# A change to a kernel

A Trainium2 kernel in raw Bass. Each change is traced through the code before it is run; then its result is given, and at the end why.

## The inputs

From the reference program:

~~~python
D_MODEL = 1024
BATCH = 1
SEQ = 512
DEPTH = 1
HEAD_DIM = 64
SCALE = HEAD_DIM ** -0.5
EPS = 1e-6
NEG = -1e30
DIL_PAIRS = ((128, 1), (512, 4), (2048, 16))
N_DIL_GROUPS = len(DIL_PAIRS)
HEADS_A = 8
WIDTH_A = N_DIL_GROUPS * HEADS_A * HEAD_DIM
OUT_A = HEADS_A * HEAD_DIM
ROT_DIM_A = HEAD_DIM // 4
THETA_PARTIAL = 500000.0
HEADS_B_Q = 8
HEADS_B_KV = 2
WIDTH_B_Q = HEADS_B_Q * HEAD_DIM
WIDTH_B_KV = HEADS_B_KV * HEAD_DIM
OUT_B = WIDTH_B_Q
Q_BLOCK = 128
GRID_W = 64
THETA_AXIAL = 10000.0
N_BRANCHES = 2
IN_COLS = 3 * WIDTH_A + WIDTH_B_Q + 2 * WIDTH_B_KV + N_BRANCHES * D_MODEL
N_EXPERTS = 32
TOP_K = 4
D_FF = 1024
SWIGLU_LIMIT = 7.0
SWIGLU_ALPHA = 1.702
EXPERT_BLOCK = 128
DEPTH_2 = 2
CHUNK = 64
NEG_INF = -1e30
N_BRANCH = 3
BR_WIDTH = 512
SGU_BLOCK = 128
SGU_GROUPS = 8
SGU_GROUP_DIM = BR_WIDTH // SGU_GROUPS
MLA_HEADS = 8
MLA_NOPE = 64
MLA_ROPE = 32
MLA_V = 64
MLA_QK = MLA_NOPE + MLA_ROPE
MLA_Q_RANK = 256
MLA_KV_RANK = 128
ROPE_BASE = 10000.0
def setup_inputs(seed=0):
    out = dict(first_inputs(seed))
    for name, value in second_inputs(seed + 1).items():
        if name != "x":
            out[name + "_2"] = value
    return out
def setup_inputs(seed=0):
    import zlib
    import numpy as np
    out = dict(_drawn_inputs(seed))
    spreads = {}
    factors = {'b_gate': 6.055,
     'kn_a': 4.745,
     'qn_b': 3.036,
     'b_gate_up': 3.193,
     'b_down': 3.562,
     'sgu_ln_b_2': 5.314,
     'mla_q_norm_g_2': 5.081,
     'mla_kv_norm_g_2': 3.425}
    for name, (base, spread) in spreads.items():
        noise = np.random.default_rng([zlib.crc32(name.encode()), seed]).standard_normal(out[name].shape)
        drawn = base * np.exp(spread * noise) if base else spread * noise
        out[name] = __import__('jax').numpy.asarray(drawn.astype(out[name].dtype))
    for name, factor in factors.items():
        out[name] = (out[name] * factor).astype(out[name].dtype)
    return out
~~~

## The kernel

This version passes the check below. Parts that the changes do not touch are left out, as marked.

~~~python
from contextlib import ExitStack
import numpy as np
import concourse.bass as bass
from concourse import mybir
P = 128
S = 512
TT = S // P
D = 1024
E = 64
EPS = 1e-6
NEG = -1e30
ATT_SCALE = E ** -0.5
DILATIONS = ((128, 1), (512, 4), (2048, 16))
GRID_W = 64
NE, TOPK = 32, 4
LIMIT, ALPHA = 7.0, 1.702
BS = 96
LPE = -(-S // BS)
# ... lines 19 to 86 left out
def build(nc, A, out):
    ctx = ExitStack()
    with ctx:
        consts = constant_parts()
        AR = ctx.enter_context(nc.sbuf_tensor("arena", [P, 53200], F32))
# ... lines 92 to 96 left out
        X, HT, W, CON = 0, 4096, 8192, 12288
# ... lines 98 to 128 left out
        names = ("ident_in x0_in x1_in x2_in x3_in x_nat x_done post_in gains_in const_in mask_in grow_in norm_sq norm_ms norm_sd norm_h tr tr_free "
# ... lines 130 to 132 left out
                 "h2_out logit_mm top_rdy top_exp sel_rdy pos_mm addr_rdy listed gathered gmat_rdy table_rdy "
                 "slot_in ch0 ch1 ch2 ch3 ch4 ch5 ch_free xt xt_free gu_rdy gu_out act_g sig_g act_rdy rows_out "
                 "y_rdy rsc_rdy tok_rdy scattered all_out bdown_in comb0 comb1 comb2 comb3 gt_rdy x_out "
# ... lines 136 to 145 left out
        SEM = {n: ctx.enter_context(nc.semaphore(n)) for n in names}
        BASE = 16
        FROM_ZERO = set("gates_out share_in near_out near_in warm gain_mm cleared fill_w ident_in mla_in x0_in x1_in x2_in x3_in x_nat post_in gains_in const_in mask_in grow_in w0_in w1_in wb0_in wb1_in h2_out gb_in gathered slot_in ch0 ch1 ch2 "
# ... lines 149 to 157 left out
        def apart(eng, count):
            if not isinstance(count, int):
                eng.sem_inc(SEM["seen"])
        V, AC, G, PE = nc.vector, nc.scalar, nc.gpsimd, nc.tensor
# ... lines 162 to 245 left out
        def dense_pe(pe, c, k, lhsT, kt, ncols, before=None, moving=None, early=None):
# ... lines 247 to 275 left out
        class Quarters:
# ... lines 277 to 349 left out
            def act(self, act, c, k, f, i, n=512, across=False):
                T, F, w = c.of("T") + k, c.of("F") + f, 256 if across else n // 2
                bank, after, read = ((0, 1, 3), (2, 3, 1), (0, 4, 2), (0, 6, 0))[i]
                act.wait_ge(SEM["part_mm"], up(7 * F + after))
                act.wait_ge(SEM["ev"], up(4 * T - read))
                AC.activation(v(self.parts[i], 2 * w), PS[:, bank, 0:2 * w], ACT.Copy).then_inc(SEM["part_out"], 1)
            def dve(self, dve, c, k, f, i, dst, n=512, across=False):
# ... lines 357 to 363 left out
                bank, after, put = ((1, 2, 1), (2, 5, 3), (None, 6, 4), (3, 7, 4))[i]
                dve.wait_ge(SEM["part_mm"], up(7 * F + after))
# ... lines 366 to 368 left out
            def gated(self, dve, c, i, gates, merged, begun):
                F = c.of("F")
                row, col = ((0, 0), (0, 1), (1, 1), (1, 0))[i]
                bank, after, put = ((1, 2, 1), (2, 5, 3), (None, 6, 4), (3, 7, 4))[i]
                other, to = ((None, 0), (None, 2), (3, 1), (None, 3))[i]
                g, m = (a[:, 2 * row:2 * row + 2, 256 * col:256 * col + 256] for a in (gates, merged))
                dve.wait_ge(SEM["part_mm"], up(7 * F + after))
# ... lines 376 to 1162 left out
        R = SC
# ... lines 1164 to 1172 left out
        ALLR, ALLT, TOK = W + 2640, W + 2640 + LPE * NE, W + 2600
# ... lines 1174 to 1184 left out
        def gather(pool, n):
            pool.wait_ge(SEM["tok_rdy"], up(n))
            apart(pool, n)
            G.indirect_dma_start(out=v(XG, D), out_offset=None, in_=H2D,
                                 in_offset=bass.IndirectOffsetOnAxis(ap=v(TOK, 1).bitcast(U32), axis=0),
                                 bounds_check=S - 1, oob_is_err=False).then_inc(SEM["gathered"], 16)
# ... lines 1191 to 1209 left out
        def router_stage():
# ... lines 1211 to 1247 left out
            def dve_(dve, c):
# ... lines 1249 to 1309 left out
                def rows_of_lists(first, n):
                    nobody, found_, rows_, tokens = (v(o + first, n) for o in (R + 1856, TAB + 1024, ALLR, ALLT))
# ... lines 1312 to 1321 left out
                V.tensor_copy(v(TOK, 1).bitcast(I32), v(ALLT, 1).bitcast(I32)).then_inc(SEM["tok_rdy"], 1)
# ... lines 1323 to 1412 left out
        RSC, BCUR = W + 2561, W + 2564
# ... lines 1414 to 1420 left out
        def expert_stage():
# ... lines 1422 to 1424 left out
            rsc, tok = (v(o, 1).bitcast(I32) for o in (RSC, TOK))
            def column(at, col):
                return AR[:, bass.ds(col + at, 1)].bitcast(I32)
# ... lines 1428 to 1433 left out
            def sp_(sp, c):
# ... lines 1435 to 1452 left out
                sp.wait_ge(SEM["gathered"], 16 * final + 32)
                apart(sp, 16 * final + 32)
            def pe_(pe, c):
# ... lines 1456 to 1459 left out
                def gather_T(n, free=0):
                    pe.wait_ge(SEM["gathered"], 16 * n)
# ... lines 1462 to 1569 left out
                    pe.wait_ge(SEM[f"comb{tt}"], 16)
                    for n in range(2):
                        for k in (2, 3):
                            PE.matmul(PS[:, SUMS[tt] + n], v(DIAG + P * (2 * tt + k - 6), P), v(BIG + 4096 * tt + D * k + 512 * n, 512),
                                      start=(k == 2), stop=False)
                last_rows(0, True)
                last_rows(1, True)
                for tt in (2, 3):
                    two_rows(tt)
                    last_rows(tt, False)
            def act_(act, c):
                act.wait_ge(SEM["first_rdy"], up(1))
                final = last_block(act)
                def copy_T(n):
                    act.wait_ge(SEM["xt"], up(n))
                    apart(act, n)
                    AC.activation(v(XT, D), PS[:, 4:6].rearrange("p a b -> p (a b)"), ACT.Copy).then_inc(SEM["xt_free"], 1)
                copy_T(1)
                act.wait_ge(SEM["gt_mm"], up(1))
                AC.activation(v(GT, S, NE), PS[0:NE, 6], ACT.Copy)
                AC.activation(v(SEL, S, NE, BS), PS[BS:P, 7], ACT.Copy).then_inc(SEM["gt_rdy"], 1)
                with act.Fori(0, final + 1) as j:
                    few = entry(act, FEW, j, 1)
                    def gate(h):
                        act.wait_ge(SEM["act_g"], up(2 * j + h + 1))
                        apart(act, 2 * j + h + 1)
                        AC.activation(v(SG_, 512), v(GS_, 512), ACT.Sigmoid, scale=ALPHA).then_inc(SEM["sig_g"], 1)
                    def rows_ready():
                        act.wait_ge(SEM["ch_free"], up(12 * j + 24))
                        apart(act, 12 * j + 24)
                        act.wait_ge(SEM["rows_out"], up(j))
                        apart(act, j)
                    def rows_of_block(more):
                        for h in range(2):
                            act.wait_ge(SEM["ch_free"], up(12 * j + 16 + 4 * h))
                            apart(act, 12 * j + 16 + 4 * h)
                            last = AC.activation(v(GU_ + 512 * h, 512), PS[:, 4 + h], ACT.Copy)
                            if more:
                                last = AC.activation(v(GV_ + 256 * h, 256), PS[:, 3 - h, 0:256], ACT.Copy)
                            last.then_inc(SEM["gu_out"], 1)
                            gate(h)
                        copy_T(j + 2)
                        rows_ready()
                        AC.activation(v(Y_, 512, HB), PS[0:HB, 6], ACT.Copy)
                        last = AC.activation(v(Y_ + 512, 512, HB), PS[HB:P, 7], ACT.Copy)
                        if more:
                            for g in range(4):
                                last = AC.activation(v(Y_ + 256 * g, 256, QB, HB), PS[QB * g:QB * (g + 1), 7 - g // 2, 0:256], ACT.Copy)
                        last.then_inc(SEM["y_rdy"], 1)
                    with act.If(few > 0):
                        rows_of_block(False)
                    with act.Else():
                        rows_of_block(True)
                    act.wait_ge(SEM["table_rdy"], up(1))
                AC.activation(v(SM + 320, 1), ident[:, 0:1], ACT.Sqrt)
            def dve_(dve, c):
                final = last_block(dve)
                dve.wait_ge(SEM["gathered"], 16)
                V.tensor_copy(tok, column(ALLT, entry(dve, BCOL, 1, LISTS - 1))).then_inc(SEM["tok_rdy"], 1)
                def last_gates():
                    here_last = entry(dve, BCOL, final, LISTS - 1)
                    V.tensor_copy(v(TOKF, 1, BS), column(ALLT, here_last)[0:BS])
                    V.drain()
                    for tt in range(TT):
                        V.tensor_scalar(v(TOKF + 1 + tt, 1, BS), v(TOKF, 1, BS), float(PART), float(-P * PART * tt), ALU.mult, ALU.add)
                    V.drain()
                    dve.wait_ge(SEM["share_in"], 16)
                    for tt in range(TT):
                        last = V.scalar_tensor_tensor(v(SEL + P * tt, P, BS), v(CO["iota_p"], P, BS), v(TOKF + 1 + tt, 1, BS),
                                                      v(SEL + P * tt, P, BS), ALU.is_equal, ALU.mult)
                    last.then_inc(SEM["sel_made"], 1)
                    for i in range(4):
                        V.tensor_scalar(v(DIAG + P * i, P), ident, v(GATES + 8 + 4 * (i // 2) + 2 + i % 2, 1), None, ALU.mult)
                    V.drain().then_inc(SEM["diag_rdy"], 1)
                def block(j, ends):
                    e = entry(dve, BE, j, NE - 1)
                    V.tensor_copy(v(BCUR, 16), dyn(BT + e * 16, 16))
                    if ends:
                        V.drain()
                        last_gates()
# ... lines 1650 to 1660 stand in the diff
                        dve.wait_ge(SEM["gu_rdy"], up(2 * j + h + 1))
                        apart(dve, 2 * j + h + 1)
                        V.tensor_tensor(g, PS[:, 2 * h].rearrange("p (f t) -> p f t", f=4), bias(0), ALU.add)
                        V.drain()
                        V.tensor_scalar(g, g, LIMIT, None, ALU.min).then_inc(SEM["act_g"], 1)
                        V.tensor_tensor(u, PS[:, 2 * h + 1].rearrange("p (f t) -> p f t", f=4), bias(8), ALU.add)
                        V.drain()
                        V.tensor_scalar(u, u, LIMIT, -LIMIT, ALU.min, ALU.max)
                        V.drain()
                        V.scalar_tensor_tensor(v(US_, 512), v(US_, 512), 1.0, v(GS_, 512), ALU.add, ALU.mult)
                        V.drain()
                        dve.wait_ge(SEM["sig_g"], up(2 * j + h + 1))
                        apart(dve, 2 * j + h + 1)
                        V.tensor_tensor(v(AT_ + 512 * h, 512), v(US_, 512), v(SG_, 512), ALU.mult)
                        V.drain().then_inc(SEM["act_rdy"], 1)
                    if not ends:
                        dve.wait_ge(SEM["rows_out"], up(j))
                        apart(dve, j)
                        V.tensor_copy(rsc, column(ALLR, here)).then_inc(SEM["rsc_rdy"], 1)
                with dve.Fori(0, final) as j:
                    block(j, False)
                block(final, True)
            def pool_(pool, c):
                pool.wait_ge(SEM["first_rdy"], up(1))
                G.memset(v(Y_, D, BS), 0.0)
                G.drain()
                final = last_block(pool)
                def next_rows(n):
                    pool.wait_ge(SEM["xt"], up(n - 1))
                    apart(pool, n - 1)
                    gather(pool, n)
                def scatter(n):
                    pool.wait_ge(SEM["y_rdy"], up(n))
                    apart(pool, n)
                    pool.wait_ge(SEM["rsc_rdy"], up(n))
                    apart(pool, n)
                    G.indirect_dma_start(out=YD, out_offset=bass.IndirectOffsetOnAxis(ap=rsc.bitcast(U32), axis=0),
                                         in_=y, in_offset=None,
                                         bounds_check=S * TOPK - 1, oob_is_err=False).then_inc(SEM["scattered"], 16)
                def scatter_over(n):
                    pool.wait_ge(SEM["scattered"], 16 * n)
                    apart(pool, 16 * n)
                    pool.sem_inc(SEM["rows_out"])
                next_rows(2)
                pool.wait_ge(SEM["gt_rdy"], up(1))
                pool.dma_start(GATES_T, v(GT, S, NE)).then_inc(SEM["gates_out"], 16)
                next_rows(3)
                e_last = entry(pool, BE, final, NE - 1)
                pool.wait_ge(SEM["gates_out"], 16)
                pool.dma_start(v(SEL, S, BS), GATES_T[bass.ds(e_last, 1)].rearrange("o t -> (o t)").partition_broadcast(BS)).then_inc(SEM["share_in"], 16)
                pool.wait_ge(SEM["cleared"], 16)
                scatter(1)
                with pool.Fori(1, final) as j:
                    next_rows(j + 3)
                    scatter_over(j)
                    scatter(j + 1)
                scatter_over(final)
                pool.sem_inc(SEM["all_out"])
                pool.wait_ge(SEM["gathered"], final * 16 + 32)
                apart(pool, final * 16 + 32)
            return Stage({}, sp=sp_, pe=pe_, act=act_, dve=dve_, pool=pool_, fenced=False)
        def combine_stage():
            def dve_(dve, c):
                for tt in range(TT):
                    dve.wait_ge(SEM[f"comb{tt}"], 16)
                    weighted_rows(tt, range(4 if tt < 2 else 2))
                    dve.wait_ge(SEM["comb_mm"], up(tt + 1))
                    last = V.tensor_tensor(x3[:, tt], x3[:, tt], PS[:, SUMS[tt]:SUMS[tt] + 2].rearrange("p a b -> p (a b)"), ALU.add)
                    last.then_inc(SEM["x_done"], 1)
                    if tt:
                        norm_pre.mean(dve, c, tt - 1)
                        norm_pre.scale(dve, c, tt - 1)
                norm_pre.mean(dve, c, TT - 1)
                norm_pre.scale(dve, c, TT - 1)
            def act_(act, c):
                for tt in range(TT):
                    norm_pre.square(act, c, tt)
                    norm_pre.root(act, c, tt)
                    if tt:
                        norm_pre.copy(act, c, tt - 1)
# ... lines 1741 to 2367 left out
~~~

## The check

Each version is built for the chip and then run in the instruction-level simulator with its race detector on. The run must end, and the outputs must be finite and agree with the reference within bounds. A version can fail by a data race, a semaphore race, a deadlock, NaN or inf, wrong values, a read of memory that it has not written, or a refusal by the build. The simulator fills memory that was never written with NaN and refuses most reads of bytes that still belong to an earlier tile.

## Change 1, to the kernel above

~~~diff
--- before.py
+++ after.py
@@ -1650,11 +1650,14 @@
                     else:
                         here = entry(dve, BCOL, j, LISTS - 1)
                         after = entry(dve, BCOL, j + 2, LISTS - 1)
-                        dve.wait_ge(SEM["gathered"], 16 * j + 32)
-                        apart(dve, 16 * j + 32)
-                        V.tensor_copy(tok, column(ALLT, after))
-                        V.drain().then_inc(SEM["tok_rdy"], 1)
+                        def tokens_after():
+                            dve.wait_ge(SEM["gathered"], 16 * j + 32)
+                            apart(dve, 16 * j + 32)
+                            V.tensor_copy(tok, column(ALLT, after))
+                            V.drain().then_inc(SEM["tok_rdy"], 1)
                     for h in range(2):
+                        if h and not ends:
+                            tokens_after()
                         g, u, s_ = v2(GS_, 4, P), v2(US_, 4, P), v2(SG_, 4, P)
                         def bias(o):
                             return v(BCUR + o + 4 * h, 4).unsqueeze(2).to_broadcast([P, 4, P])
~~~

### Trace

1. The diff has one file and two touched places, both in `block(j, ends)` on VectorE.
 - In the `else` branch, the wait on `gathered`, the `apart`, `V.tensor_copy(tok, ...)` and `V.drain().then_inc(SEM["tok_rdy"], 1)` become the body of `tokens_after()`. Touched: TOK (column W + 2600), ALLT, `gathered`, `tok_rdy`.
 - In the `h` loop, `if h and not ends: tokens_after()` runs that body at h = 1 only, in non-final blocks.

2. Counts. `tok_rdy` gets 1 from the router, 1 from `dve_` before the loop, then one per non-final block. The helper runs once per block (h = 1), so block 0 gives 3, block 5 gives 8 and block final-1 gives final + 2. `gather(pool, n)` waits for n, and the pool's last call is `next_rows(j + 3)` at j = final - 1, which is n = final + 2. The totals match the passing code.

3. Does the later token write close a cycle? In block j VectorE now stops mid-block for `16 * j + 32`, which is gather j + 2. That gather needs `tok_rdy` j + 2, given in block j - 1 (before the loop for j = 0), and `xt` j + 1. For j = 0, `next_rows(2)` needs `xt` 1, which PE raises in `gather_T(1)` before its block 0. For j = 5, gather 7 is issued in pool trip 4, behind `scatter(4)` of trip 3, which needs `rsc_rdy` 4 from the end of VectorE's block 3. All of these are earlier work. The order inside PE's block is left out, but block j's rows come from gather j + 1 and gather_T(j + 2) needs tokens of block j - 1. The printed lines show no cycle.

4. May TOK be overwritten while a gather reads its offsets? The write still follows the wait for gather j + 2, the last one issued with the old contents, and the pool cannot issue gather j + 3 before `tok_rdy` j + 3. The DMA page of the Trainium skill says that the full increment means the data has landed. The write and its waiting reader remain ordered.

5. Which orderings left the old place along with the block? The removed `V.drain()` stood after `V.tensor_copy(v(BCUR, 16), dyn(BT + e * 16, 16))`. Is that drain needed by anything other than TOK? The next engine instructions for a non-final block at h = 0 are now:
 - `V.tensor_copy(v(BCUR, 16), ...)`, writing columns W + 2564 to W + 2579;
 - the register loads through `entry` (its body is left out);
 - `dve.wait_ge(SEM["gu_rdy"], up(2 * j + h + 1))` and `apart`;
 - `V.tensor_tensor(g, PS[:, 2 * h]..., bias(0), ALU.add)`, reading `v(BCUR + 0, 4)`, columns W + 2564 to W + 2567.

 The read covers the first four columns just written, and no engine instruction or drain lies between them.

6. Does the wait on `gu_rdy` order the pair? That semaphore reports that the products in the PSUM banks are ready. Neither the BCUR copy nor anything that VectorE issues between it and this wait carries a `then_inc`, so no other engine can have waited for it and `gu_rdy` cannot vouch for it. `apart` only does `sem_inc` on `seen`, with nothing waiting on it here. The VectorE page of the Trainium skill says that program order on that engine does not make a read after a write safe without a semaphore or an intervening op, and that waits and semaphore operations do not count as instructions reaching the engine. The final block keeps its own drain in `if ends: V.drain()`, so only the non-final path lost the ordering.

7. Trips. Four choices per token over S = 512 give 2048 rows, so at 96 rows a block there are at least 22 blocks and `final` is at least 21. The loop runs, and j = 0 meets the pair at once. At j = 10 it is the same pair. At j = final - 1 likewise; at j = final the explicit drain separates it.

8. Other neighbours. At h = 1 `bias(0)` and `bias(8)` follow several drains, as does `bias(8)` at h = 0 after the drain behind g. The new BCUR write of block j + 1 follows the drain carrying `act_rdy` of block j. The TOK copy at h = 1 comes after the `act_rdy` drain of h = 0, and touches no column of g, u or BCUR. These places stay ordered.

9. Weighing: semaphore totals and the gather chain hold, while the BCUR write and the h = 0 bias read are unordered on every schedule from the first block. The forecast is that the race detector reports an SBUF data race on BCUR in VectorE's first non-final block, ahead of any consequence in values.

Verdict before the run: it fails with a data race (chance of passing: 4 in 100).

### Result

The version failed with a data race.

~~~text
RaceCondition: Single-core race (core 0)
READ(arena) without proper synchronization with prior op WRITE(arena) which is DVE instruction #962, but this READ is only synchronized with DVE instructions through #960.
Prior Instruction I-13217 : DVE TensorCopy out=[dt.float32@arena_set+10756:[[53200, 128], [1, 16]]] in=[dt.float32@arena_set:R[DVE_tmp_13224][[53200, 128], [1, 16]]] 
Current Instruction I-13262 : DVE TensorTensor out=[dt.float32@arena_set+9216:[[53200, 128], [1, 512]]] in=[dt.float32@banks_set:[[4096, 128], [1, 512]], dt.float32@arena_set+10756:[[53200, 128], [1, 4], [0, 128]]] op=AluOpType.add 
~~~

## Trying a fix

Steps 5 and 6 found this fault. BCUR is 8192 + 2564 = 10756: DVE #962 (I-13217) writes 16 columns there, and I-13262, the h = 0 `bias(0)` add, reads the first 4 while synchronized only through #960. A drain must again stand between them in non-final blocks.

~~~diff
--- before.py
+++ after.py
@@ -1651,4 +1651,5 @@
                         here = entry(dve, BCOL, j, LISTS - 1)
                         after = entry(dve, BCOL, j + 2, LISTS - 1)
+                        V.drain()
                         def tokens_after():
                             dve.wait_ge(SEM["gathered"], 16 * j + 32)
~~~

The new `V.drain()` runs in every non-final block after the BCUR copy and before the h = 0 bias read; the final block keeps its own. It carries no increment, so `tok_rdy` still ends at final + 2, and the token copy stays at h = 1 with its own drain. What remains is a fault that the first one hid, such as a cycle through PE's left-out block order; the printed gather chain needs only earlier blocks, so that risk is small. Chance of passing: 93 in 100.

The patched version passed the check.

The run confirms that a bare drain clears the race and that `tokens_after()` at h = 1 brings no reported deadlock or race; it was not run on a chip. The patch cures the fault and keeps the whole change. It gives up only the drain-free start of non-final blocks, which now drain once more than before the change. One drain right after the BCUR copy, replacing the one under `if ends:`, would likewise serve both branches. A drain is not the only thing that can stand between the pair: a wait on a semaphore that the BCUR copy increments would order them too. Neither variant was run.

## Why change 1 failed

The deciding rule is on the Trainium skill's VectorE page: program order does not make a read after a write on that engine safe. Before the change, the drain that carried `tok_rdy` stood between the BCUR write and the first bias read, although it was written for the token copy. The PSUM page states that a drain waits for the engine to go idle. By the VectorE page a chip could read stale biases too; how often the time spent in the `gu_rdy` wait would hide that is not run.

The trace in hindsight. The forecast was right. Steps 5 and 6 decided it, and they hold: the moved drain had ordered the pair, and neither `gu_rdy` nor `apart` replaces it. The pass of the patched version, which keeps `tokens_after()` at h = 1, bears out steps 2 to 4 for the simulator: the later token write brings neither a deadlock nor a race on TOK. Step 3 left PE's order inside a block open because those lines are not printed; step 5 likewise noted that the body of `entry` is left out.

To carry over. When a block that ends in a drain is moved later on VectorE, list every earlier write on that engine which the drain also covered, and check whether a read of it now comes before the drain's new place with no other drain and no wait that covers that write between the two.
